# A change to a kernel

A Trainium2 kernel in Tile. Each change is traced through the code before it is run; then its result is given, and at the end why.

## The inputs

From the reference program:

~~~python
D_MODEL = 2048
BATCH = 1
SEQ = 512
DEPTH = 1
MEM_LEN = 256
ML_HEADS = 4
ML_QK = 256
ML_V = 512
ML_CHUNK = 64
CONV_W = 4
ML_QK_W = ML_HEADS * ML_QK
ML_V_W = ML_HEADS * ML_V
FOX_HEADS = 16
FOX_HD = 128
FOX_W = FOX_HEADS * FOX_HD
Q_BLOCK = 128
X_HEADS = 4
X_HD = D_MODEL // X_HEADS
PEER_HEADS = 8
N_KEYS = 128
N_EXPERTS = N_KEYS * N_KEYS
PEER_DK = 256
PEER_TOPK = 16
PEER_TOK_BLOCK = 128
LN_EPS = 1e-5
DN_ALPHA = (2 * DEPTH) ** 0.25
DN_BETA = (8 * DEPTH) ** -0.25
SPLIT_SIZES = (ML_QK_W, ML_QK_W, ML_V_W, ML_V_W, ML_HEADS, ML_HEADS,
               FOX_W, FOX_W, FOX_W, FOX_HEADS, D_MODEL, D_MODEL)
IN_PROJ_W = sum(SPLIT_SIZES)
kernel_name = 'hybrid_mlstm_fox_peer_deepnorm'
F32 = jnp.float32
_drawn_inputs = setup_inputs
def setup_inputs(seed: int = 0) -> dict:
    key = jax.random.key(seed)
    ks = jax.random.split(key, 24)
    nrm = lambda k, shape, s: jax.random.normal(k, shape, F32) * s
    dinv = D_MODEL ** -0.5
    gate_b = jnp.stack([nrm(ks[5], (DEPTH, ML_HEADS), 0.1),
                        jnp.linspace(3.0, 6.0, ML_HEADS)[None, :] + nrm(ks[6], (DEPTH, ML_HEADS), 0.1)], axis=1)
    return {
        'x': jax.random.normal(ks[0], (BATCH, SEQ, D_MODEL), F32),
        'mem': jax.random.normal(ks[1], (BATCH, MEM_LEN, D_MODEL), F32),
        'w_in': nrm(ks[2], (DEPTH, D_MODEL, IN_PROJ_W), dinv),
        'ml_conv_w': nrm(ks[3], (DEPTH, CONV_W, 2 * ML_QK_W), CONV_W ** -0.5),
        'ml_conv_b': nrm(ks[4], (DEPTH, 2 * ML_QK_W), 0.02),
        'ml_gate_b': gate_b,
        'ml_norm_w': 1.0 + nrm(ks[7], (DEPTH, ML_V_W), 0.02),
        'fox_f_b': jnp.linspace(1.0, 4.0, FOX_HEADS)[None, :] + nrm(ks[8], (DEPTH, FOX_HEADS), 0.1),
        'w_branch_ml': nrm(ks[9], (DEPTH, ML_V_W, D_MODEL), ML_V_W ** -0.5 * DN_BETA),
        'w_branch_fox': nrm(ks[10], (DEPTH, FOX_W, D_MODEL), FOX_W ** -0.5 * DN_BETA),
        'w_out': nrm(ks[11], (DEPTH, D_MODEL, D_MODEL), dinv * DN_BETA),
        'w_xq': nrm(ks[12], (DEPTH, D_MODEL, D_MODEL), dinv),
        'w_xkv': nrm(ks[13], (DEPTH, D_MODEL, 2 * D_MODEL), dinv),
        'w_xo': nrm(ks[14], (DEPTH, D_MODEL, D_MODEL), dinv * DN_BETA),
        'peer_wq': nrm(ks[15], (DEPTH, D_MODEL, PEER_HEADS * PEER_DK), dinv),
        'peer_sub_keys': nrm(ks[16], (DEPTH, PEER_HEADS, 2, N_KEYS, PEER_DK // 2), (PEER_DK // 2) ** -0.5),
        'peer_u': nrm(ks[17], (DEPTH, N_EXPERTS, D_MODEL), dinv),
        'peer_v': nrm(ks[18], (DEPTH, N_EXPERTS, D_MODEL), DN_BETA * PEER_HEADS ** -0.5),
        'ln_w': 1.0 + nrm(ks[19], (DEPTH, 3, D_MODEL), 0.02),
        'ln_b': nrm(ks[20], (DEPTH, 3, D_MODEL), 0.02),
    }
def setup_inputs(seed=0):
    import zlib
    import numpy as np
    out = dict(_drawn_inputs(seed))
    spreads = {}
    factors = {'ml_conv_b': 8.0, 'ml_norm_w': 8.0}
    for name, (base, spread) in spreads.items():
        noise = np.random.default_rng([zlib.crc32(name.encode()), seed]).standard_normal(out[name].shape)
        drawn = base * np.exp(spread * noise) if base else spread * noise
        out[name] = __import__('jax').numpy.asarray(drawn.astype(out[name].dtype))
    for name, factor in factors.items():
        out[name] = (out[name] * factor).astype(out[name].dtype)
    return out
~~~

## The kernel

This version passes the check below. Parts that the changes do not touch are left out, as marked.

~~~python
import math
from contextlib import ExitStack
import numpy as np
import concourse.bass as bass
import concourse.tile as tile
from concourse import mybir
from concourse.masks import make_identity
F32 = mybir.dt.float32
F32R = mybir.dt.float32r
BF16 = mybir.dt.bfloat16
I32 = mybir.dt.int32
U32 = mybir.dt.uint32
# ... lines 13 to 17 left out
P = 128
# ... lines 19 to 36 left out
J = 16
# ... lines 38 to 41 left out
def build(tc, I, out):
    nc = tc.nc
    NC_ = PKEYS
    with ExitStack() as ctx:
        cp = ctx.enter_context(tc.tile_pool(name="const", bufs=1))
        dp = ctx.enter_context(tc.tile_pool(name="scratch", bufs=1, space=DRAM))
        ps = ctx.enter_context(tc.tile_pool(name="ps", bufs=1, space=PSUM))
        wp = ctx.enter_context(tc.tile_pool(name="w", bufs=1))
        cnt, turn = [0], [0]
        def nm(s):
            cnt[0] += 1
            return f"{s}_{cnt[0]}"
        def pool(name, side=None):
            return tc.tile_pool(name=name, bufs=1, reuse_waits="tile", side=side)
        def shift(name, n, side=None):
            p = ExitStack()
            p.enter_context(pool(name, side)).tile([P, n // 4], F32, tag="shift", name=nm("shift"))
            return p
        ctx.enter_context(shift("base", 224, "right"))
        def mm_bank():
            return ps.tile([P, 512], F32, tag="mm", bufs=5, name=nm("mm"))
        def sm_bank():
            turn[0] = (turn[0] + 1) % 3
            if turn[0] == 2:
                return ps.tile([P, 512], F32, tag="s1", bufs=1, name=nm("sm"))
            return ps.tile([P, 512], F32, tag="s2", bufs=2, name=nm("sm"))
        def pair(pool, tag, bufs, n=512):
            h = pool.tile([P, n], F32R, tag=tag, bufs=bufs, name=nm(tag + "h"))
            l = pool.tile([P, n], F32R, tag=tag, bufs=bufs, name=nm(tag + "l"))
            return h, l
        def parts(a, b, n):
            return [(a[:, i:i + n], b[:, i:i + n]) for i in range(0, 512, n)]
        def drain(g):
            for _ in g:
                pass
        def mix(a, b, n):
            live = True
            for i, _ in enumerate(a):
                if live and int((i + 1) / n) > int(i / n):
                    live = next(b, 0) is None
        def after(i, j):
            tc.add_manual_dep(i.ins, j.ins.name, mybir.DependencyInfo(
                mybir.DependencyClass.NoSync, mybir.DependencyReason.DATA), reason="order")
        def pace(i, j):
            tc.add_manual_dep(i.ins, j.ins.name, mybir.DependencyInfo(
                mybir.DependencyClass.Sync, mybir.DependencyReason.DATA), reason="pace")
        ident = cp.tile([P, P], F32, tag="ident", name="ident")
        make_identity(nc, ident)
        warm = mm_bank()
        for i in range(40):
            nc.tensor.transpose(warm[:, :P], ident, ident)
        identb = cp.tile([P, P], BF16, tag="identb", name="identb")
        nc.vector.tensor_copy(identb, ident)
        caus = cp.tile([P, P], F32, tag="caus", name="caus")
        nc.gpsimd.memset(caus, 1.0)
        nc.gpsimd.affine_select(out=caus, in_=caus, pattern=[[1, P]], compare_op=ALU.is_ge,
                                fill=0.0, base=0, channel_multiplier=-1)
        maskb = cp.tile([P, P], BF16, tag="maskb", name="maskb")
        nc.gpsimd.memset(maskb, 0.0)
        nc.gpsimd.affine_select(out=maskb, in_=maskb, pattern=[[-1, P]], compare_op=ALU.is_ge,
                                fill=NEG, base=0, channel_multiplier=1)
        ones = cp.tile([P, 1], F32, tag="ones", name="ones")
        nc.vector.memset(ones, 1.0)
        tail = cp.tile([P, 16, 3], F32, tag="tail", name="tail")
        iota = cp.tile([P, P], F32, tag="iota", name="iota")
        ei = [cp.tile([P, P], I32, tag=f"ei{t}", name=f"ei{t}") for t in range(2)]
        nc.gpsimd.iota(ei[0], pattern=[[1, P]], base=0, channel_multiplier=0)
        nc.vector.tensor_copy(iota, ei[0])
        def const_in(name, shape):
            t = cp.tile(shape, F32, tag=name, name="c_" + name)
            nc.gpsimd.dma_start(t, I[name])
            return t
        gbias = const_in("gate_b", [68, 1])
        convw = const_in("conv_w", [P, 16, 4])
        convb = const_in("conv_b", [P, 16])
        normw = const_in("norm_w", [P, 16])
        lnwT = const_in("ln_wT", [P, 3, 16])
        lnbT = const_in("ln_bT", [P, 3, 16])
        cols = cp.tile([P, 2, TB, 4], F32, tag="cols", name="cols")
        gg = [cp.tile([P, P], F32, tag=f"gg{t}", name=f"gg{t}") for t in range(2)]
        ticks = []
        raws = {"n": 0, "pools": [wp], "idle": 0}
# ... lines 124 to 130 stand in the diff
                raw = rows_tile("raw")
            else:
                p = raws["pools"][raws["n"] % len(raws["pools"])]
                raw = p.tile([P, 2048], F32, tag="raw", bufs=1 if p is raws.get("one") else 2, name=nm("raw"))
            i = raws["last"] = nc.sync.dma_start(raw[:, :n], src)
            if raws.get("order"):
                if raws["order"][1] is not None:
                    after(i, raws["order"][1])
                raws["order"] = (raws["order"][0] - 1, i) if raws["order"][0] > 1 else None
            return raw
        put = []
        ring = {"n": 0, "tiles": [wp.tile([P, 4096], F32R, tag="ring", name="ring0")]}
        def add_ring(p):
            ring["tiles"].append(p.tile([P, 4096], F32R, tag="ring", name=nm("ring")))
        def shares(raw, cost, hold=None):
            wide = len(ring["tiles"]) > 1
            for i in range(1 if wide else 2):
                ring["n"] += 1
                if wide:
                    t = ring["tiles"][ring["n"] % len(ring["tiles"])]
                    hi, lo, src = t[:, 0:2048], t[:, 2048:4096], raw
                else:
                    t, o = ring["tiles"][0], (ring["n"] % 2) * 1024
                    hi, lo = t[:, o:o + 1024], t[:, 2048 + o:3072 + o]
                    src = raw[:, i * 1024:(i + 1) * 1024]
                for c in range(0, 2048 if wide else 1024, 1024):
                    x = nc.scalar.copy(hi[:, c:c + 1024], src[:, c:c + 1024])
                    if hold is not None:
                        after(x, hold)
# ... lines 160 to 165 stand in the diff
                    f(s, cost * (2 if wide else 1))
                yield (hi, lo, 0, 2048) if wide else (hi, lo, i * 1024, 1024)
        def aps(src):
            return src if isinstance(src, list) else [src[i] for i in range(src.shape[0])]
        def group_ws(src, X, nb, evac):
            src = aps(src)
            n = nb * P
            per = 2 if nb == 2 else 1
            banks = [mm_bank() for _ in range(4 // per)]
            last = 4 * len(src) - 1
            first = {}
            def mm(s, w, x, start=False, stop=False):
                o = banks[s // per][:, (s % per) * n:(s % per + 1) * n]
                i = nc.tensor.matmul(o, w, x, start=start and s % per == 0, stop=stop and s % per == per - 1)
                if s not in first:
                    first[s] = i
                    if s % per:
                        after(i, first[s - 1])
            for kt, ap in enumerate(src):
                raw = load_raw(ap)
                for wh, wl, o, w in shares(raw, nb):
                    for kk in range(w // 512):
                        k = 4 * kt + o // 512 + kk
                        xh, xl = X[k]
                        for s in range(4):
                            c = slice(kk * 512 + s * P, kk * 512 + (s + 1) * P)
                            mm(s, wh[:, c], xh, start=k == 0)
                            mm(s, wh[:, c], xl)
                    for kk in range(w // 512):
                        k = 4 * kt + o // 512 + kk
                        xh, xl = X[k]
                        for s in range(4):
                            c = slice(kk * 512 + s * P, kk * 512 + (s + 1) * P)
                            mm(s, wl[:, c], xh, stop=k == last)
                if kt < len(src) - 1:
                    yield
            for b in range(4 // per):
                evac(b, banks[b][:, :per * n])
            yield
        def group_as(src, X, nb, evac):
            src = aps(src)
            banks = [mm_bank() for _ in range(nb)]
            last = 4 * len(src) - 1
            for kt, ap in enumerate(src):
                raw = load_raw(ap)
                for wh, wl, o, w in shares(raw, nb):
                    for kk in range(w // 512):
                        k = 4 * kt + o // 512 + kk
                        xh, xl = X[k]
                        c = slice(kk * 512, (kk + 1) * 512)
                        for t in range(nb):
                            tt = slice(t * P, (t + 1) * P)
                            nc.tensor.matmul(banks[t], xh[:, tt], wh[:, c], start=k == 0, stop=False)
                            nc.tensor.matmul(banks[t], xl[:, tt], wh[:, c], start=False, stop=False)
                    for kk in range(w // 512):
                        k = 4 * kt + o // 512 + kk
                        xh, xl = X[k]
                        c = slice(kk * 512, (kk + 1) * 512)
                        for t in range(nb):
                            tt = slice(t * P, (t + 1) * P)
                            nc.tensor.matmul(banks[t], xh[:, tt], wl[:, c], start=False, stop=k == last)
                if kt < len(src) - 1:
                    yield
            for t in range(nb):
                evac(t, banks[t])
            yield
        def turn4(src):
            bank = sm_bank()
            for s in range(4):
                nc.tensor.transpose(bank[:, s * P:(s + 1) * P], src[:, s * P:(s + 1) * P], ident)
# ... lines 236 to 259 left out
        wi = I["w_in"]
        r0s = ExitStack()
        r0 = r0s.enter_context(pool("r0"))
# ... lines 263 to 265 left out
        def gates_stage(gp):
            gw = gp.tile([P, 16, 68], F32, tag="graw", name="gw")
            nc.sync.dma_start(gw, I["gate_w"])
            gwh = gp.tile([P, 16, 68], F32R, tag="gwh", name="gwh")
            gwl = gp.tile([P, 16, 68], F32R, tag="gwl", name="gwl")
            split(gwh, gwl, gw)
# ... lines 272 to 276 left out
            raw = load_raw(I["x0T"])
            for q in range(4):
                a, b = pr0()
                split(a, b, raw[:, q * 512:(q + 1) * 512])
# ... lines 281 to 283 left out
            for i in range(4):
                raw = load_raw(I["x1T"][i], 1536)
                for q in range(4):
                    a, b = pair(gp, "gx", 4, 384)
                    split(a, b, raw[:, q * 384:(q + 1) * 384])
# ... lines 289 to 315 left out
            for tb in range(TB):
                for w, src in enumerate((gi, m)):
                    o = (w * TB + tb) * 4
                    nc.tensor.transpose(pt[:, o:o + 4], src[s4, tb * P:(tb + 1) * P], ident[s4, 32:36])
# ... lines 320 to 343 left out
        def ml0(mp, hT, m0):
            def mt(tag, bufs, n=512):
                return mp.tile([P, n], F32, tag=tag, bufs=bufs, name=nm(tag))
            for h in range(ML_H):
                box = {}
                def ev_qk(t, b, h=h, box=box):
# ... lines 350 to 352 left out
                    pre = mp.tile([P, 4, P + 4], F32, tag="pre", bufs=2, name=nm("pre"))
                    nc.vector.memset(pre[:, :, 0:4], 0.0)
                    nc.scalar.copy(pre[:, :, 4:], bank.rearrange("p (s c) -> p s c", s=4))
                    q = mt("qk", 2)
                    for i in range(2):
                        nc.vector.tensor_copy(tail[:, 8 * i + 2 * h:8 * i + 2 * h + 2], pre[:, 2 * i:2 * i + 2, P + 1:])
                        for s in range(2):
                            c = 2 * i + s
                            conv(q[:, c * P:(c + 1) * P], pre[:, c], 8 * i + 2 * h + s)
# ... lines 362 to 399 left out
            for g in range(4):
# ... lines 401 to 404 left out
                def ev_b(t, b, box=box):
                    nc.vector.tensor_mul(box["g"], box["g"], b)
                    m0.append(box["g"])
                yield from group_as(wi[12 + g], X0, 1, ev_g)
                yield from group_as(I["w_br_ml"][g], hT, 1, ev_b)
        def fx0(fp, yT, m0, G):
            def ft(tag, bufs, n=512):
                return fp.tile([P, n], F32, tag=tag, bufs=bufs, name=nm(tag))
            for qd in range(4):
# ... lines 414 to 437 left out
                for s in range(4):
                    sl = slice(s * P, (s + 1) * P)
                    i = nc.tensor.matmul(bank[:, sl], box["q"][:, sl], box["k"][:, sl], start=True, stop=False)
                    if j is not None:
                        after(i, j)
                    j = nc.tensor.matmul(bank[:, sl], identb, maskb, start=False, stop=True)
                    after(j, i)
# ... lines 445 to 461 left out
                split(a, l, bank)
                yT.extend(parts(a, l, P))
            sg = []
            def ev_g(t, b):
                sg.append(ft("sg", 4))
# ... lines 467 to 469 left out
            def ev_b(t, b):
# ... lines 471 to 475 left out
                split(a, l, bank)
                G.extend(parts(a, l, P))
            for g in range(4):
                yield from group_as(I["w_br_fx"][g], yT, 1, ev_b)
# ... lines 480 to 486 left out
        def ml1(mp, X, hpool, hT):
# ... lines 488 to 490 left out
            for h in range(ML_H):
                qk = {}
                def ev_qk(s, b, h=h, qk=qk):
                    j = 8 * (s // 2) + 2 * h + s % 2
                    t = mt("pre", 3, n + 4)
# ... lines 496 to 516 left out
                for sb in range(TB):
# ... lines 518 to 524 left out
                    pts.append((p, q0))
# ... lines 526 to 541 left out
                for c in range(4):
# ... lines 543 to 550 left out
                    hT.append((a, b))
            for g in range(4):
# ... lines 553 to 556 left out
                for i, _ in enumerate(group_ws(I["w_br_ml"][g], hT, 3, ev_b)):
                    yield
                    if i == 1:
                        for q in range(4):
                            sg.append(mt("qk", 6, n))
                            nc.sync.dma_start(sg[q], sgd[g * 4 + q])
        def fx1(X, ypool, yT, galloc, G):
            n = 384
            with pool("fxa", side="right") as fp:
# ... lines 566 to 573 left out
                def fox_head(h, q, k, kp, vs, off):
# ... lines 575 to 577 left out
                    for t in range(3):
# ... lines 579 to 584 left out
                        after(j, i)
# ... lines 586 to 594 left out
                        pr.append(p)
                    pts = []
                    for kb in range(TB):
# ... lines 598 to 607 left out
                        pts.append(w)
# ... lines 609 to 613 left out
                    split(a, l, bank[:, :n])
                    yT.append((a, l))
# ... lines 616 to 638 left out
            with pool("fxg", side="right") as gp:
# ... lines 640 to 648 left out
                for g in range(4):
                    def ev_b(s, b, g=g):
# ... lines 651 to 656 left out
                        split(a, l, t)
                        G.append((a, l))
                    yield from group_ws(I["w_br_fx"][g], yT, 3, ev_b)
        class Ends:
# ... lines 661 to 665 left out
            def residual(self, X_, W, first):
                nb, r = self.nb, self.r
                self.sts = self.xp.tile([P, 2, 32], F32, tag="sts", bufs=3, name=nm("rst"))
                for g in range(4):
                    def ev(t, b, g=g):
                        if first:
                            xr = self.t("f", 3)
                            rows = slice((self.b0 + t) * P, (self.b0 + t + 1) * P)
                            self.ld.dma_start(xr, I["x"][rows, g * 512:(g + 1) * 512])
                            r[t][g] = self.rp.tile([P, 512], F32, tag="r", bufs=4 * nb, name=nm("r"))
                        else:
                            xr = r[t][g]
                        nc.vector.scalar_tensor_tensor(r[t][g], xr, ALPHA, b, op0=ALU.mult, op1=ALU.add)
                        nc.vector.bn_stats(self.sts[:, t, 6 * g:6 * g + 6], r[t][g])
                    yield from group_as(W[g], X_, nb, ev)
            def norm(self, i, o, alloc, dst, mid=None):
# ... lines 682 to 686 left out
                last = nc.vector.scalar_tensor_tensor(v[3], v[0], -1.0, v[2], op0=ALU.mult, op1=ALU.mult)
                if mid:
                    mid(last)
                cpb = 4 // nb
                w = nb * P
                for g in range(4):
# ... lines 693 to 700 left out
                    for cc in range(nb):
# ... lines 702 to 715 left out
                                nc.vector.tensor_scalar(f[:, sl], bank[:, sl], lw_, lb_, op0=ALU.mult, op1=ALU.add)
                        a, l = alloc()
                        if a.shape[1] == 512:
                            split(a, l, f)
                            o.extend(parts(a, l, w))
                        else:
                            av = a.rearrange("p (s c) -> p s c", s=2)[:, :, 0:w]
                            split(av, l.rearrange("p (s c) -> p s c", s=2), f.rearrange("p (s c) -> p s c", s=2))
                            o.extend((av[:, i], l[:, i * w:(i + 1) * w]) for i in range(2))
                        fs.append(f)
                    for t in range(nb):
                        bank = sm_bank()
                        for c in range(4):
                            q = (c % cpb) * w + t * P
                            nc.tensor.transpose(bank[:, c * P:(c + 1) * P], fs[c // cpb][:, q:q + P], ident)
                        nc.scalar.copy(r[t][g], bank)
                        if dst:
                            self.st.dma_start(x2d[self.b0 + t, :, g], r[t][g])
            def attend(self, X1, alloc, PT):
                nb = self.nb
                for hp in range(2):
                    got = {}
                    def ev(t, bank, got=got):
                        p = self.t("p", 2)
                        st = self.xp.tile([P, 6], F32, tag="xst", bufs=4, name=nm("xst"))
                        bv = bank.rearrange("p (h m) -> p h m", h=2)
                        nc.vector.tensor_reduce(out=st[:, 0:2], in_=bv, axis=AX.X, op=ALU.max, negate=True)
                        for h in range(2):
                            sl = slice(h * MEM, (h + 1) * MEM)
                            nc.scalar.activation(p[:, sl], bank[:, sl], AF.Exp, bias=st[:, h:h + 1],
                                                 accum_out=st[:, 2 + h:3 + h])
                        nc.vector.reciprocal(st[:, 4:6], st[:, 2:4])
                        for h in range(2):
                            sl = slice(h * MEM, (h + 1) * MEM)
                            if self.b0:
                                nc.scalar.activation(p[:, sl], p[:, sl], AF.Copy, scale=st[:, 4 + h:5 + h])
                            else:
                                nc.vector.tensor_scalar(p[:, sl], p[:, sl], st[:, 4 + h:5 + h], None, op0=ALU.mult)
                        got[t] = p
                    yield from group_as([Ad[hp, i].rearrange("p a b c -> p (a b c)") for i in range(4)], X1, nb, ev)
                    cpb, w = 4 // nb, nb * P
                    for b in range(nb):
                        bank = sm_bank()
                        for c in range(cpb):
                            s = cpb * b + c
                            for t in range(nb):
                                nc.tensor.transpose(bank[:, c * w + t * P:c * w + (t + 1) * P],
                                                    got[t][:, s * P:(s + 1) * P], ident)
                        a, l = alloc()
                        split(a, l, bank)
                        PT.extend(parts(a, l, w))
        Bv = [[Bd[g, i].rearrange("p a c -> p (a c)") for i in range(2)] for g in range(4)]
        def mem_stage(xp, MT):
            for h in range(X_H):
                KT = []
                def ev_k(b, bank, KT=KT):
                    a, l = pair(xp, "kv", 8)
                    nc.scalar.activation(a, bank, AF.Copy, scale=X_D ** -0.5)
                    nc.vector.scalar_tensor_tensor(l, bank, X_D ** -0.5, a.bitcast(F32),
                                                   op0=ALU.mult, op1=ALU.subtract)
                    KT.extend(parts(a, l, MEM))
                yield from group_ws(I["w_xkv"][h], MT, 2, ev_k)
                for g in range(4):
                    def ev_a(b, bank, g=g, h=h):
                        t = xp.tile([P, 512], F32, tag="mo", bufs=3, name=nm("mo"))
                        nc.scalar.copy(t, bank)
                        nc.gpsimd.dma_start(Ad[h // 2, g, :, 2 * b:2 * b + 2, h % 2],
                                            t.rearrange("p (s c) -> p s c", s=2))
                    yield from group_ws([I["w_xqT"][g, h]], KT, 2, ev_a)
            for h in range(X_H):
# ... lines 786 to 792 stand in the diff
                    def ev_b(m, bank, g=g, h=h):
                        t = xp.tile([P, 512], F32, tag="mo", bufs=3, name=nm("mo"))
                        nc.scalar.copy(t, bank)
                        j = 2 * h + m
                        nc.gpsimd.dma_start(Bd[g, j // 4, :, j % 4], t)
                    yield from group_as([I["w_xo"][g, h]], VT, 2, ev_b)
        class Choice:
            def __init__(self, pl, tp, nb, lean=False):
                self.tp, self.nb, self.lean, self.gate = tp, nb, lean, None
                self.sel = {n: [pl.tile([P, P], F32, tag=f"{n}{t}", name=nm(f"sel_{n}{t}")) for t in range(nb)]
                            for n in ("i0", "i1")}
                self.gates = pl.tile([P, nb, P], F32, tag="g2", name=nm("sel_g"))
                self.sel["g"] = [self.gates[:, t] for t in range(nb)]
            def top16(self, vals, n, v, ix):
                i = nc.vector.max(out=v[:, 0:8], in_=vals)
                if self.gate is not None:
                    after(i, self.gate)
                nc.vector.max_index(out=ix[:, 0:8], in_max=v[:, 0:8], in_values=vals)
                m = self.tp.tile([P, P], F32, tag="rep", bufs=2, name=nm("rep"))
                nc.vector.match_replace(out=m[:, :n], in_to_replace=v[:, 0:8], in_values=vals, imm_value=-3.4e38)
                nc.vector.max(out=v[:, 8:16], in_=m[:, :n])
                nc.vector.max_index(out=ix[:, 8:16], in_max=v[:, 8:16], in_values=m[:, :n])
            def select(self, t, h0, sc):
                sel = self.sel
                def w(tag, shape, dt=F32, bufs=2):
                    return self.tp.tile([P] + list(shape), dt, tag=tag, bufs=bufs, name=nm(tag))
                v, ix = w("v", [4, 16]), w("ix", [4, 16], U32)
                for j in range(4):
                    self.top16(sc[:, j * P:(j + 1) * P], P, v[:, j], ix[:, j])
                ixf = w("ixf", [4, 16])
                nc.vector.tensor_copy(ixf, ix)
                cand = w("cand", [2, 112], bufs=1)
                vv = v.rearrange("p (h q) k -> p h q k", q=2)
                ii = ixf.rearrange("p (h q) k -> p h q k", q=2)
                full = [P, 2, 16, 16]
                for o, i0, n, m in ((0, 0, 4, 16), (64, 4, 12, 4)):
                    nc.vector.tensor_tensor(cand[:, :, o:o + n * m].rearrange("p h (a b) -> p h a b", a=n),
                                            vv[:, :, 0, i0:i0 + n].unsqueeze(3).to_broadcast([P, 2, n, m]),
                                            vv[:, :, 1, 0:m].unsqueeze(2).to_broadcast([P, 2, n, m]), op=ALU.add)
                b, pos = w("b", [2, 16]), w("pos", [3, 2, 16], U32)
                for j in range(2):
                    self.top16(cand[:, j], 112, b[:, j], pos[:, 0, j])
                for q, n in ((1, 4), (2, 2)):
                    nc.vector.tensor_scalar(pos[:, q], pos[:, 0], n, None, op0=ALU.logical_shift_right)
                pp = w("pp", [3, 2, 16])
                nc.vector.tensor_copy(pp, pos)
                pf = w("pf", [2, 2, 16])
                nc.vector.scalar_tensor_tensor(pf[:, 0], pp[:, 2], 12.0, pp[:, 1], op0=ALU.subtract, op1=ALU.max)
                nc.vector.tensor_scalar(pp[:, 2], pf[:, 0], 4.0, 48.0, op0=ALU.mult, op1=ALU.add)
                nc.vector.scalar_tensor_tensor(pp[:, 2], pf[:, 0], 16.0, pp[:, 2], op0=ALU.mult, op1=ALU.min)
                nc.vector.tensor_sub(pf[:, 1], pp[:, 0], pp[:, 2])
                it = iota[:, 0:16].unsqueeze(1).unsqueeze(1).to_broadcast(full)
                sl = slice(h0 * 16, h0 * 16 + 32)
                for q, n in ((0, "i0"), (1, "i1")):
                    eq = w("eq", [2, 16, 16], bufs=1)
                    nc.vector.tensor_tensor(eq, pf[:, q].unsqueeze(3).to_broadcast(full), it, op=ALU.is_equal)
                    nc.vector.tensor_mul(eq, eq, ii[:, :, q].unsqueeze(2).to_broadcast(full))
                    nc.vector.tensor_reduce(out=sel[n][t][:, sl].rearrange("p (h k) -> p h k", h=2), in_=eq,
                                            axis=AX.X, op=ALU.add)
                nc.vector.tensor_tensor(sel["g"][t][:, sl].rearrange("p (h k) -> p h k", h=2), b,
                                        b[:, :, 0:1].to_broadcast([P, 2, 16]), op=ALU.subtract)
            def soften(self):
                nb = self.nb
                e = self.gates.rearrange("p t (h k) -> p (t h) k", k=16)
                sm = self.tp.tile([P, 8 * nb], F32, tag="s", bufs=2, name=nm("s"))
                nc.scalar.activation(e, e, AF.Exp)
                nc.vector.tensor_reduce(out=sm, in_=e, axis=AX.X, op=ALU.add)
                nc.vector.reciprocal(sm, sm)
                nc.vector.tensor_tensor(e, e, sm.unsqueeze(2).to_broadcast([P, 8 * nb, 16]), op=ALU.mult)
            def run(self, X2, ld):
                tp, nb = self.tp, self.nb
                for g in range(4):
                    qT = {}
                    ks = tp.tile([P, 4, P], F32, tag="keysT", bufs=2 - self.lean, name=nm("keysT"))
                    if nb == 1:
                        ld.dma_start(ks, I["keysT"][:, 4 * g:4 * g + 4])
# ... lines 869 to 876 left out
                    if nb == 1:
                        yield from group_as(I["peer_wq"][g], X2, 1, ev_q)
                    else:
                        for i, _ in enumerate(group_ws(I["peer_wq"][g], X2, 2, ev_q)):
                            yield
                            if i == 2:
                                after(ld.dma_start(ks, I["keysT"][:, 4 * g:4 * g + 4]), raws["last"])
# ... lines 884 to 908 left out
        def gather(table, t, k, s):
            rows = rows_tile("rows")
            i = nc.gpsimd.indirect_dma_start(out=rows, out_offset=None, in_=I[table],
# ... lines 912 to 918 left out
        def job_u(t, k, s):
# ... lines 920 to 922 left out
            def use(s2):
# ... lines 924 to 929 left out
                after(i, s2)
# ... lines 931 to 934 left out
        def job_v(t, k, s):
            rows = gather("peer_v", t, k, s)
            def use(s2):
# ... lines 938 to 943 left out
                after(i, s2)
# ... lines 945 to 955 left out
        def fin_load():
            del lw[:]
            for n in ("ln_w", "ln_b"):
                t = rows_tile("lw")
                nc.sync.dma_start(t, I[n][2].partition_broadcast(P))
                lw.append(t)
        def fin_gathered(t):
            acc = tok[t]["x2l"]
            st = gat["pool"].tile([P, 32], F32, tag="fst", bufs=2, name=nm("fst"))
            for g in range(4):
                nc.vector.bn_stats(st[:, 6 * g:6 * g + 6], acc[:, g * 512:(g + 1) * 512])
            nc.vector.bn_aggr(st[:, 24:26], st[:, 0:24])
            for q in range(2):
                sl = slice(q * 1024, (q + 1) * 1024)
                i = fin_low(acc[:, sl], st, lw[0][:, sl])
            fin_head(st)
            for q in range(2):
                sl = slice(q * 1024, (q + 1) * 1024)
                fin_high(acc[:, sl], st, lw[1][:, sl])
                nc.sync.dma_start(out[t * P:(t + 1) * P, sl], acc[:, sl])
            return i
        def add_jobs(t):
            jobs.extend((f, t, k) for f in (job_u, job_v) for k in range(NC_))
        def tick(s, cost):
            n = state["n"] = state["n"] + 1
            state["s"] = s
            while state["later"] and state["later"][0][0] <= n:
                state["later"].pop(0)[1](s)
            state["credit"] = min(state["credit"] + state["rate"] * cost * state["mult"], 2.0)
            while state["credit"] >= 1.0 and state["done"] < len(jobs):
                state["credit"] -= 1.0
                f, t, k = jobs[state["done"]]
                state["done"] += 1
                state["later"].append((n + state["lag"], f(t, k, s)))
        def set_rate(units):
            state["rate"] = (len(jobs) - state["done"]) / units
            state["credit"] = 0.0
        ms_ = ExitStack()
        ms_.enter_context(shift("memt0", 64, "right"))
        mtp = ms_.enter_context(pool("memt", side="right"))
        wx = ExitStack()
        wx.enter_context(shift("wx0", 192, "right"))
        raws["pools"].append(wx.enter_context(pool("wx", side="right")))
        add_ring(raws["pools"][1])
        hT, yT, m0, G0 = [], [], [], []
        def take(g, n):
            for _ in range(n):
                next(g, 0)
        def behind(g, n, free=1):
            def mid(last):
                take(g, free)
                ring["gate"] = last
                take(g, n - free)
                ring["gate"] = None
            return mid
        def first_block():
            with pool("ml0") as mp:
                yield from ml0(mp, hT, m0)
            with pool("fx0") as fp:
                yield from fx0(fp, yT, m0, G0)
            e["wr"] = ExitStack()
            add_ring(e["wr"].enter_context(pool("wr0")))
            e["xs"] = ExitStack()
            e["x"] = Ends(e["xs"].enter_context(pool("xa0")), 0, 1, nc.gpsimd, nc.gpsimd)
            yield from e["x"].residual(G0, I["w_out"], True)
        e = {}
        def late_parts(src, n, alloc, w):
            class Lazy:
                def __init__(self):
                    self.l = []
                def __getitem__(self, k):
                    while len(self.l) <= k:
                        raw = load_raw(src[len(self.l) * n // (4 * w)], w * 4)
                        for q in range(4):
                            a, b = alloc()
                            split(a, b, raw[:, q * w:(q + 1) * w])
                            self.l += [(a[:, i:i + n], b[:, i:i + n]) for i in range(0, w, n)]
# ... lines 1033 to 1038 stand in the diff
            for _ in range(3):
                next(ms)
            with pool("gates", side="right") as gp:
                gates_stage(gp)
            take(ms, 4)
            mix(first_block(), ms, MIX)
            X1, X2, PT = [], [], []
            e["x"].norm(0, X1, pr0, False, behind(ms, 2))
            take(ms, 2)
            mix(e["x"].attend(X1, pr0, PT), ms, 1)
            drain(ms)
        wx.close()
        del raws["pools"][1:], ring["tiles"][1]
        ms_.close()
        big = ExitStack()
        ap_ = big.enter_context(pool("bigA", side="right"))
        def prA():
            return pair(ap_, "A", 32, 384)
        X = late_parts(I["x1T"], 384, prA, 384)
        bs = ExitStack()
        hp_ = []
        def prB():
            return pair(hp_[0], "B", 32, 384)
        hT, yT, G = [], [], []
        mls = ExitStack()
        def second():
            with pool("mlg", side="right") as gp:
                g = ml1_gates(gp, X)
                yield next(g)
                raws["pools"] = [wp, gp]
                yield from g
# ... lines 1070 to 1076 stand in the diff
        take(ml, 1)
        with pool("pick0") as pp:
            c = Choice(pp, pp, 1, True)
            mix(c.run(X2, nc.gpsimd), ml, 2)
            c.indices(0)
        del ring["tiles"][1:]
        e["wr"].close()
        r0s.close()
        gat["pool"] = ctx.enter_context(pool("gat"))
        hp_.append(bs.enter_context(pool("bigB")))
        add_jobs(0)
        set_rate(820.0)
        ticks.append(tick)
        drain(ml)
        mls.close()
# ... lines 1092 to 1098 stand in the diff
            return pair(bp, "B", 16)
        xs = ExitStack()
        xp = xs.enter_context(pool("xa1"))
        rs = ExitStack()
        e1 = Ends(xp, 1, 1, nc.sync, nc.scalar, rs.enter_context(pool("xr1")))
        e2 = Ends(xp, 2, 2, nc.sync, nc.scalar)
        Gb = [(h[:, :P], l[:, :P]) for h, l in G]
# ... lines 1106 to 1112 stand in the diff
        drain(res)
        big.close()
        cs = ExitStack()
        cpl = cs.enter_context(pool("x1c", side="right"))
        res = e1.residual(PTb, Bv, False)
        e2.norm(0, X1c, lambda: pair(cpl, "X", 16), False, behind(res, 3, 2))
        att = e2.attend(X1c, pr1, PTc)
        mix(res, att, 2)
        e1.norm(1, X2b, pr1, True, behind(att, 2))
        rs.close()
        with pool("pick1") as pp:
            c = Choice(pp, pp, 1)
            cr = c.run(X2b, nc.sync)
            for i in range(15):
                next(cr)
                if i % 5 == 4:
                    take(att, 1)
            drain(att)
            cs.close()
            ctx.enter_context(shift("x2c0", 64, "right"))
            fpl = ctx.enter_context(pool("x2c", side="right"))
            ctx.enter_context(shift("x2p0", 224, "right"))
            xlead = ctx.enter_context(pool("x2p", side="right")).tile([P, 528], F32R, tag="X0", name="X0h")
            def prX(n=[0]):
                n[0] += 1
                if n[0] > 1:
                    return pair(fpl, "X", 15)
                return xlead, fpl.tile([P, 512], F32R, tag="X", bufs=15, name=nm("Xl"))
            res = e2.residual(PTc, Bv, False)
            take(res, 1)
            next(cr)
            drain(res)
            next(cr)
            def mid(last):
                c.gate = last
                take(cr, 1)
                ring["gate"] = last
                take(cr, 2)
                ring["gate"] = None
            e2.norm(1, X2, prX, True, mid)
            next(cr, 0)
            c.indices(1)
        pre = ExitStack()
        pp = pre.enter_context(pool("pre", side="right"))
        while state["done"] < len(jobs):
            raise RuntimeError(f"{len(jobs) - state['done']} jobs left")
        add_jobs(1)
        state["lag"] = 2
        set_rate(980.0)
        state["mult"] = 0.65
        xs.close()
        bb.close()
        gap = ctx.enter_context(pool("gap"))
        rws = ExitStack()
        rw = rws.enter_context(pool("rw"))
        gas, at = {}, [0]
        ahead = [min(NC_, max(LOOK, c + 2 * GA - 2)) for c in range(NC_)]
        turn_ = list(range(J, LOOK)) + list(range(J)) + list(range(LOOK, NC_))
        spilled = {turn_[a] // 2 for a in range(LOOK - 2 * GA + 2)}
        abank = [None]
        def next_a(hold=None):
            c = turn_[at[0]]
            at[0] += 1
            if c % 2 == 0:
                abank[0] = ps.tile([P, 512], F32, tag="s2", bufs=2, name=nm("pa"))
            bank = abank[0][:, (c % 2) * H:(c % 2 + 1) * H]
            raw = load_raw(I["uT"][c])
            for uh, ul, o, w in shares(raw, 2.1, hold):
                for kk in range(w // P):
                    k = o // P + kk
# ... lines 1183 to 1185 left out
                    if k == 0 and c % 2:
                        after(i, abank[1])
# ... lines 1188 to 1195 left out
            if c % 2:
                def evac(x, pa=abank[0]):
                    ga = gap.tile([P, 512], F32, tag="ga", bufs=GA, name=nm("ga"))
                    i = nc.scalar.activation(ga, pa, AF.Gelu)
                    if x is not None:
                        after(i, x)
# ... lines 1202 to 1205 left out
                if state["put"]:
                    put.append(evac)
                else:
                    evac(None)
        raws["pools"], raws["one"], raws["n"] = [wp, rw, wp, gap, rw], gap, -1
        raws["order"] = (6, None)
# ... lines 1212 to 1221 left out
        raws["pools"] = [wp, gap, wp]
# ... lines 1223 to 1226 left out
        gp = gs.enter_context(pool("gbuild", side="right"))
# ... lines 1228 to 1262 left out
        pre.close()
        mn = ctx.enter_context(pool("main"))
# ... lines 1265 to 1267 left out
        def late(i):
            after(i, state["s"])
# ... lines 1270 to 1281 left out
        def stage_h(c):
# ... lines 1283 to 1286 left out
            ga = gas.pop(c // 2)
            gv = ga.rearrange("p (c b t) -> p c b t", c=2, t=64)
            i = nc.vector.tensor_mul(gv, gv, gt.rearrange("p b c t -> p c b t"))
            after(i, state["s"])
            a, b = pair(mn, "hp", J + 2)
            split(a, b, ga)
            hs[c], hs[c + 1] = parts(a, b, H)
        fst, nxt_h = {}, [2]
        def stage_o(c0, dh, fill):
            banks = [[o_bank() for g in range(2)] for t in range(HB)]
            last = c0 + J == NC_
            for jj in range(J // 2):
                if last and dh and jj == J // 2 - 5:
                    if state["done"] < len(jobs):
                        raise RuntimeError(f"{len(jobs) - state['done']} jobs left")
                    while state["later"]:
                        state["later"].pop(0)[1](state["s"])
                    fin_load()
                raw = load_raw(I["vD"][c0 // 2 + jj, dh])
                for vh, vl, o, w in shares(raw, 2.0):
# ... lines 1307 to 1315 left out
                    end = last and dh and jj == J // 2 - 1
# ... lines 1317 to 1331 left out
                if last and dh and jj == J // 2 - 4:
                    first_norm = fin_gathered(1)
            for t in range(HB):
                for g in range(2):
# ... lines 1336 to 1338 left out
                    else:
                        i = nc.vector.tensor_add(o, o, banks[t][g])
                        if last and dh:
                            after(i, first_norm)
                if last:
# ... lines 1344 to 1369 left out
        while put:
            put.pop(0)(None)
# ... lines 1372 to 1392 left out
def layout(a):
# ... lines 1394 to 1401 left out
    pieces.append(w[:, GML:GML + D])
    for q in range(4):
        pieces += [w[:, c + 512 * q:c + 512 * q + 512] for c in (FQ, FK, FV)]
    pieces.append(w[:, GFX:GFX + D])
# ... lines 1406 to 1421 left out
    for n, k in (("w_br_ml", "w_branch_ml"), ("w_br_fx", "w_branch_fox"), ("w_out", "w_out"),
                 ("w_xkv", "w_xkv"), ("w_xo", "w_xo"), ("peer_wq", "peer_wq")):
# ... lines 1424 to 1432 left out
    r["memT"] = _rows(a["mem"][0])
    return r
def kernel(**inputs):
# ... lines 1436 to 1438 left out
    arrays, I = {}, {}
    for name, a in layout({n: np.asarray(v) for n, v in inputs.items()}).items():
        arrays["in_" + name] = a = np.ascontiguousarray(a)
        I[name] = nc.dram_tensor("in_" + name, a.shape, mybir.dt.from_np(a.dtype), kind="ExternalInput").ap()
    out = nc.dram_tensor("out", (S, D), F32, kind="ExternalOutput").ap()
    with tile.TileContext(nc, schedule_with_timeline_sim=True) as tc:
        build(tc, I, out)
    r = run_bass_kernel_spmd(nc, [arrays], core_ids=[0])
    return r.results[0]["out"].reshape(1, S, D)
~~~

## The check

Each version is built for the chip and then run in the instruction-level simulator with its race detector on. The run must end, and the outputs must be finite and agree with the reference within bounds. A version can fail by a data race, a semaphore race, a deadlock, NaN or inf, wrong values, a read of memory that it has not written, or a refusal by the build. The simulator fills memory that was never written with NaN and refuses most reads of bytes that still belong to an earlier tile. Tile gives a tile its slot at its first write; tiles of one tag take their slots in the order in which the code first writes them, while other ready work may be reordered; a deadlock over slots is found when the kernel is built.

## Change 1, to the kernel above

~~~diff
--- before.py
+++ after.py
@@ -124,7 +124,19 @@
         def split(hi, lo, src):
             nc.scalar.copy(hi, src)
             return nc.vector.tensor_sub(lo, src, hi.bitcast(F32))
+        def halves(*srcs):
+            tiles = []
+            for src in srcs:
+                raws["n"] += 1
+                p = raws["pools"][raws["n"] % len(raws["pools"])]
+                tiles.append(p.tile([P, 2048], F32, tag="raw", bufs=2, name=nm("raw")))
+            for o in (0, 1024):
+                for src, raw in zip(srcs, tiles):
+                    nc.sync.dma_start(raw[:, o:o + 1024], src[:, o:o + 1024])
+            return tiles
         def load_raw(src, n=2048):
+            if raws.get("pre"):
+                return raws["pre"].pop(0)
             raws["n"] += 1
             raws["idle"] = raws["idle"] + 1 if jobs and state["done"] >= len(jobs) else 0
             if raws["idle"] > 6 and raws["n"] % 2:
@@ -160,6 +172,8 @@
                 while put:
                     put.pop(0)(x)
                 s = nc.vector.tensor_sub(lo, src, hi.bitcast(F32))
+                if "once" in ring:
+                    after(s, ring.pop("once"))
                 if ring.get("gate") is not None:
                     after(s, ring["gate"])
                 for f in ticks:
@@ -786,7 +800,7 @@
                 VT = []
                 def ev_v(b, bank, VT=VT):
                     a, l = pair(xp, "kv", 8)
-                    split(a, l, bank)
+                    ring["once"] = split(a, l, bank)
                     VT.extend(parts(a, l, MEM))
                 yield from group_ws(I["w_xkv"][4 + h], MT, 2, ev_v)
                 for g in range(4):
@@ -1033,6 +1047,7 @@
                     return self.l[k]
             return Lazy()
         MT = late_parts(I["memT"], MEM, lambda: pair(mtp, "M", 16), 512)
+        raws["pre"] = halves(I["memT"][0], I["w_xkv"][0][0])
         MT[0]
         with shift("mem0", 64, "right"), pool("mem", side="right") as xp:
             ms = mem_stage(xp, MT)
@@ -1070,7 +1085,7 @@
                 raws["pools"] = [wp]
             yield from ml1(mls.enter_context(pool("ml1", side="right")), X, prB, hT)
         ml = second()
-        take(ml, 2)
+        take(ml, 3)
         mix(e["x"].residual(PT, Bv, False), ml, 2)
         e["x"].norm(1, X2, pr0, True, behind(ml, 1))
         e["xs"].close()
@@ -1092,7 +1107,7 @@
         drain(fx1(X, prB, yT, prA, G))
         bs.close()
         ctx.enter_context(shift("w20", 192))
-        add_ring(ctx.enter_context(pool("w2")))
+        w2 = ctx.enter_context(pool("w2"))
         bb = ExitStack()
         bp = bb.enter_context(pool("bB"))
         def pr1():
@@ -1106,7 +1121,12 @@
         Gc = [(h[:, P:], l[:, P:]) for h, l in G]
         X1b, X1c, X2b, X2, PTb, PTc = [], [], [], [], [], []
         res = e2.residual(Gc, I["w_out"], True)
-        mix(e1.residual(Gb, I["w_out"], True), res, 2)
+        rb = e1.residual(Gb, I["w_out"], True)
+        take(rb, 1)
+        add_ring(w2)
+        take(rb, 1)
+        take(res, 1)
+        mix(rb, res, 2)
         e1.norm(0, X1b, pr1, False, behind(res, 2))
         take(res, 2)
         mix(e1.attend(X1b, pr1, PTb), res, 2)
~~~

### Trace

1. The hunks, in order.
 - `halves`: takes one "raw" tile per source from `raws["pools"]`, and fills them by four half-width DMAs. `load_raw` pops `raws["pre"]` if it is non-empty.
 - `shares`: a lo subtract may get one ordering edge from `ring["once"]`.
 - `ev_v`: stores its `split` result in `ring["once"]`.
 - Before `MT[0]`: `raws["pre"]` is set from `memT[0]` and `w_xkv[0][0]`.
 - `take(ml, 2)` becomes `take(ml, 3)`.
 - Pool "w2" opens where it did, but its ring tile joins later.
 - The first residual pair starts with two steps of `rb` and one of `res`, then `mix`.

2. Do the prefetched tiles reach the right callers? The list holds memT[0], then w_xkv[0][0]. `MT[0]` runs `while len(self.l) <= k`: it calls `load_raw(src[0*256//2048], 2048)`, so it pops the first, which is memT[0]. It adds four 512-wide pairs cut into 256-wide parts, so `self.l` has 8 entries and the loop stops. The next caller is `next(ms)`: `group_ws(I["w_xkv"][0], MT, 2, ev_k)` calls `load_raw(ap)` for kt=0 before it touches `X[k]`, and `aps` gives `src[0]`, which is w_xkv[0][0]. k=0..3 are cached. At kt=1 the list is empty and false, so ordinary loads resume. The match is exact.

3. Are all bytes of those tiles written before being read? The offsets are 0 and 1024, each 1024 wide, so columns 0..2047 are covered. Both consumers read at most 2048 columns. `split` for q=0,1 reads the first half, q=2,3 the second; in `shares` the copies are 1024-wide. Each read overlaps a DMA write to the same tile, so Tile puts the semaphores in. The Trainium skill's DMA page says that two DMAs are not ordered by sharing a queue. Here they write disjoint halves, and the readers wait on completion, so nothing rests on queue order.

4. Slots for these tiles: `raws["n"]` rises twice, as the two replaced loads did. With pools [wp, wx] the odd count picks wx and the even count wp. The tags are unchanged with `bufs=2`, and each pool gets one tile. The interleaved first writes are in different pools, so no tag order is disturbed. `raws["last"]` is not set by `halves`; its printed reader is in `Choice.run`, after an ordinary `load_raw` by `group_ws`. Closed.

5. Can `ring["once"]` build a cycle? `split` returns `nc.vector.tensor_sub`, and `after(s, ...)` makes a later-traced vector subtract follow it. Both are on VectorE, whose queue the Trainium skill's TensorE page calls strict FIFO, so a NoSync edge is enough. A group with nb=2 has two evacuations; the second overwrites the first, so one edge remains. The next `shares` pops it, perhaps from `first_block` through `mix`.

6. Does that edge force a slot wait round a loop? The target was traced earlier than `s`, and needs its bank (matmuls traced earlier) and its "kv" pair (bufs 8; one head's VT uses 4 tiles). Everything it waits for precedes `s` in code order. The hi copy of `s` on ScalarE is not an input of the target. Every edge points backwards in code order, so the edges by themselves close no cycle. The last value, from h=3, is popped by the w_xo group that follows in the same generator or by an interleaved one. It is closed.

7. Does the third step of `ml` run into `prB` before `hp_` is filled? Steps before `hp_.append`: residual(PT, Bv) has 4 groups of 2 pieces, 8 yields, so `mix` by 2 takes 4. Then `behind(ml, 1)` takes 1, `take(ml, 1)` 1, and `c.run` gives at least 16 yields, so at least 8. The old total is at least 16, the new at least 17. `pick1` calls its generator 15 times, then 1, 1, 1, 2 and 1, which hints at 20 yields, so 18 and 19.

8. `ml1` reaches `hT.append((a, b))` only after `ml1_gates` ends and head 0 has run its projection groups, each of 4 yields. The body of `ml1_gates` is left out. `ml1` reads `sgd[g * 4 + q]` for four g, which suggests the four gate projections are produced earlier, about 16 yields. In that case the first `prB` falls some 25 or more steps in. The margin cannot be proved from the printed lines, but no printed line puts it at step 17 or 19.

9. Other effects of that extra step: the PSUM tag "mm" has 5 slots. A `group_ws` with nb=3 holds 4 (per=1) and residual or `peer_wq` with nb=1 holds 1, so 5 in any interleaving. `raws["pools"] = [wp, gp]` was already set by the second step, so pools are the same when residual starts. "mlg" and "ml1" are on the right, "xa0" and "pick0" on the left; opening order on each side is unchanged.

10. The late `add_ring(w2)`. After `del ring["tiles"][1:]` only ring0 remains. In rb's first step `wide` is false: two shares, hi in 0..2047 and lo in 2048..4095, offsets 0 or 1024. The yield in `group_as` is outside the `shares` loop, so no generator straddles the switch. The next call sees two tiles and uses whole tiles. ring0's later hi write covers regions read by earlier matmuls, which Tile's tracking orders. Credit per load: narrow is 2 × cost, wide 1 × 2cost, equal; only the tick number rises by one.

11. Step counts: old 16 iterations of rb gave 8 steps of res. Now 2 are taken by hand, 14 remain, `mix` by 2 gives 7, plus 1 by hand: 8. res then has 8 left of 16, as the following `behind(res, 2)` and `take(res, 2)` expect. Middle trip: rb one bank, res two banks, 3 of 5. `sts` is created by rb first, then res, as before, and bn_stats follow at each group's end: rb's fourth step precedes res's fourth. Final: rb ends its fourth group before `norm`. Nothing is read unwritten.

12. Weighing: no printed line gives a race, a cycle or a stale read. The riskiest new access is the consumption of prefetched tiles by position; it closes on `load_raw(ap)` preceding any `X[k]`. The residual doubt is the hidden yield count of `ml1_gates`. The forecast is that the version passes.

Verdict before the run: it passes the check (chance of passing: 87 in 100).

### Result

The version passed the check. It also gave the right result on a Trainium2 chip.

## Why change 1 passed

A near version read memory that it had not written, or went out of bounds:

~~~text
RuntimeError: Attempt to read data for sbuf tensor raw_6_182 (id: 26) accessed memory that's uninitialized
~~~

From that version to this one:

~~~diff
--- before.py
+++ after.py
@@ -125,5 +125,17 @@
             nc.scalar.copy(hi, src)
             return nc.vector.tensor_sub(lo, src, hi.bitcast(F32))
+        def halves(*srcs):
+            tiles = []
+            for src in srcs:
+                raws["n"] += 1
+                p = raws["pools"][raws["n"] % len(raws["pools"])]
+                tiles.append(p.tile([P, 2048], F32, tag="raw", bufs=2, name=nm("raw")))
+            for o in (0, 1024):
+                for src, raw in zip(srcs, tiles):
+                    nc.sync.dma_start(raw[:, o:o + 1024], src[:, o:o + 1024])
+            return tiles
         def load_raw(src, n=2048):
+            if raws.get("pre"):
+                return raws["pre"].pop(0)
             raws["n"] += 1
             raws["idle"] = raws["idle"] + 1 if jobs and state["done"] >= len(jobs) else 0
@@ -133,15 +145,5 @@
                 p = raws["pools"][raws["n"] % len(raws["pools"])]
                 raw = p.tile([P, 2048], F32, tag="raw", bufs=1 if p is raws.get("one") else 2, name=nm("raw"))
-            if raws["n"] <= 2:
-                if raws["n"] == 2:
-                    nc.sync.dma_start(raw[:, :1024], src[:, :1024])
-                    raws.pop("rest")()
-                    i = nc.sync.dma_start(raw[:, 1024:], src[:, 1024:])
-                else:
-                    i = nc.sync.dma_start(raw[:, :1024], src[:, :1024])
-                    raws["rest"] = lambda: nc.sync.dma_start(raw[:, 1024:], src[:, 1024:])
-            else:
-                i = nc.sync.dma_start(raw[:, :n], src)
-            raws["last"] = i
+            i = raws["last"] = nc.sync.dma_start(raw[:, :n], src)
             if raws.get("order"):
                 if raws["order"][1] is not None:
@@ -1046,4 +1048,5 @@
             return Lazy()
         MT = late_parts(I["memT"], MEM, lambda: pair(mtp, "M", 16), 512)
+        raws["pre"] = halves(I["memT"][0], I["w_xkv"][0][0])
         MT[0]
         with shift("mem0", 64, "right"), pool("mem", side="right") as xp:
~~~

The easiest place to break is the second half of the first "raw" tile. `MT[0]` runs `split(a, b, raw[:, q * w:(q + 1) * w])` for q = 0 to 3 with w = 512, so it reads columns 0 to 2047 before the next `load_raw` call is traced. In this version `halves` issues all four DMAs, at o = 0 and o = 1024 for both tiles, and is called before `MT[0]`. Every byte therefore has an earlier writer, and Tile can make the reads wait for it.

The near version sent only `raw[:, :1024]` for count 1 and kept the rest in `raws["rest"]`. That ran only at count 2, the w_xkv load under `next(ms)`, after the splits for q = 2 and 3 had already been traced. Those reads had no earlier write to wait for.

The message names `raw_6_182`. Counting the printed `nm` calls (base shift, warm bank, two shifts, one ring tile) gives `raw_6` for that first tile. The message does not name the reader; a split of q = 2 or 3 is likely.

The rule is the checker's, in the message: memory must be written before a copy or subtract like those in `split` reads it. The near branch would also have matched again after `raws["n"] = -1`, but the message does not concern that; the branch is gone here.

The trace in hindsight. The forecast was right. Step 3 decided it: offsets 0 and 1024 cover columns 0 to 2047, and `split` for q = 2 and 3 reads the second half. Step 2 closes the matching of tiles to callers. The recounts agree: 8 list entries, 16 or 18 old `ml` steps against 17 or 19 new, 5 PSUM banks, 8 steps of `res`. Steps 7 and 8 rested on left-out lines and on hints about the yields of `c.run` and `ml1_gates`. The pass settles that the extra `ml` step does not reach `prB` too early, though not the exact counts. Step 12 names matching by position as the riskiest access; the near run shows that write coverage, step 3's subject, was what broke.

To carry over. When a change splits a load into parts and delays one, check that every part is issued in code before the first read of its columns, since a reader traced earlier has no write to wait for.
